# A change to a kernel

A Trainium2 kernel in Tile. Each change is traced through the code before it is run; then its result is given, and at the end why.

## The inputs

From the reference program:

~~~python
D_MODEL = 1024
BATCH = 1
SEQ = 1024
DEPTH = 1
DEC_BATCH = 8
DEC_SEQ = 8
PAST_LEN = 8192
PAGE_SIZE = 128
HEAD_DIM = 128
N_RET_HEADS = 4
N_ML_HEADS = 4
RET_W = N_RET_HEADS * HEAD_DIM
ML_W = N_ML_HEADS * HEAD_DIM
MIX_W = RET_W + ML_W
IN_COLS = 4 * RET_W + 4 * ML_W + 2 * N_ML_HEADS
D_FF = 2816
CONV_W = 3
CHUNK = 128
ROPE_BASE = 10000.0
EPS = 1e-6
M_INIT = -1e30
kernel_name = "retnet_mlstm_parallel_heads_convffn_step"
_drawn_inputs = setup_inputs
def setup_inputs(seed: int = 0) -> dict:
    key = jax.random.key(seed)
    ks = jax.random.split(key, 24)
    f32 = jnp.float32
    nrm = lambda k, shape, s: jax.random.normal(k, shape, f32) * s
    gain = lambda k, shape: 1.0 + 0.05 * jax.random.normal(k, shape, f32)
    f_bias = jnp.linspace(3.0, 6.0, N_ML_HEADS, dtype=f32)
    b_gates = jnp.concatenate([
        nrm(ks[0], (DEPTH, N_ML_HEADS), 0.01),
        f_bias[None] + nrm(ks[1], (DEPTH, N_ML_HEADS), 0.01)], axis=-1)
    return {
        "x_prompt": nrm(ks[2], (BATCH, SEQ, D_MODEL), 1.0),
        "x_sample": nrm(ks[3], (DEC_BATCH, DEC_SEQ, D_MODEL), 1.0),
        "state_ret": nrm(ks[4], (DEPTH, DEC_BATCH, N_RET_HEADS, HEAD_DIM, HEAD_DIM), 0.1),
        "state_mlstm_C": nrm(ks[5], (DEPTH, DEC_BATCH, N_ML_HEADS, HEAD_DIM, HEAD_DIM), 0.1),
        "state_mlstm_n": nrm(ks[6], (DEPTH, DEC_BATCH, N_ML_HEADS, HEAD_DIM), 0.1),
        "state_mlstm_m": nrm(ks[7], (DEPTH, DEC_BATCH, N_ML_HEADS), 1.0),
        "cache_ffn_conv": nrm(ks[8], (DEPTH, DEC_BATCH, CONV_W - 1, 2 * D_FF), 1.0),
        "pre_mix_gain": gain(ks[9], (DEPTH, D_MODEL)),
        "w_in": nrm(ks[10], (DEPTH, D_MODEL, IN_COLS), D_MODEL ** -0.5),
        "b_gates": b_gates,
        "ret_head_gain": gain(ks[11], (DEPTH, RET_W)),
        "mlstm_head_gain": gain(ks[12], (DEPTH, ML_W)),
        "w_out": nrm(ks[13], (DEPTH, MIX_W, D_MODEL), MIX_W ** -0.5),
        "post_mix_gain": gain(ks[14], (DEPTH, D_MODEL)),
        "pre_ffn_gain": gain(ks[15], (DEPTH, D_MODEL)),
        "w_up": nrm(ks[16], (DEPTH, D_MODEL, 2 * D_FF), D_MODEL ** -0.5),
        "conv_w": nrm(ks[17], (DEPTH, CONV_W, 2 * D_FF), CONV_W ** -0.5),
        "conv_b": nrm(ks[18], (DEPTH, 2 * D_FF), 0.02),
        "w_down": nrm(ks[19], (DEPTH, D_FF, D_MODEL), D_FF ** -0.5),
        "post_ffn_gain": gain(ks[20], (DEPTH, D_MODEL)),
    }
def setup_inputs(seed=0):
    import zlib
    import numpy as np
    out = dict(_drawn_inputs(seed))
    spreads = {}
    factors = {'conv_b': 3.383}
    for name, (base, spread) in spreads.items():
        noise = np.random.default_rng([zlib.crc32(name.encode()), seed]).standard_normal(out[name].shape)
        drawn = base * np.exp(spread * noise) if base else spread * noise
        out[name] = __import__('jax').numpy.asarray(drawn.astype(out[name].dtype))
    for name, factor in factors.items():
        out[name] = (out[name] * factor).astype(out[name].dtype)
    return out
~~~

## The kernel

This version passes the check below. Parts that the changes do not touch are left out, as marked.

~~~python
import math
from contextlib import ExitStack, nullcontext
import numpy as np
import concourse.bass as bass
import concourse.tile as tile
from concourse import mybir
from concourse._compat import with_exitstack
F32 = mybir.dt.float32
F32R = mybir.dt.float32r
BF16 = mybir.dt.bfloat16
AF = mybir.ActivationFunctionType
ALU = mybir.AluOpType
P = 128
D = 1024
KT = D // P
LP = 1024
NB = 8
LS = 8
TS = NB * LS
T = LP + TS
CH = 128
NCH = LP // CH
Q = T // 4
BLK = tuple((Q * i, Q) for i in range(4))
PAST = 8192
NH = 4
DFF = 2816
JT = DFF // P
EPS = 1e-6
NEG = -1e30
SCALE = P ** -0.5
KH = JT // 2
HB = 2 * Q
PLAIN = 2
LG = [math.log1p(-(2.0 ** (-5 - h))) for h in range(NH)]
V_PREMIX, V_POSTMIX, V_PREFFN, V_POSTFFN, V_HEAD = 0, 8, 16, 24, 32
V_CW, V_CB, V_BG = 40, 40 + 132, 40 + 176
V_N = V_BG + 2
C_ID, C_BLK, C_RM, C_RMS = 0, 128, 136, 136 + 128
C_RS, C_ZE, C_XI, C_XI2 = C_RMS + 128, C_RMS + 136, C_RMS + 144, C_RMS + 180
C_N = C_XI2 + 36
X_NEG, X_NEGS, X_SEL = 0, 128, 256
X_N = 256 + 1024
G, GW = 4, 32
LEAD = GW - TS // G
def _tables():
    c = np.zeros((P, C_N), np.float64)
    c[:, C_ID:C_ID + P] = np.eye(P)
    i = np.arange(P)
    own = i % GW >= LEAD
    s = np.where(own, i // GW * (TS // G) + i % GW - LEAD, 0)
    up = i[:, None] <= i[None, :]
    same = (s[:, None] // LS == s[None, :] // LS) & own[:, None] & own[None, :]
    ups = same & (s[:, None] <= s[None, :])
    c[:, C_RM:C_RM + P] = up
    c[:, C_RMS:C_RMS + P] = ups
    for h in range(NH):
        lg = LG[h]
        c[:, C_RS + h] = SCALE * np.exp(-(i + 1) * lg)
        c[:, C_RS + NH + h] = SCALE * np.exp(-(s % LS + 1) * lg)
        c[:, C_ZE + h] = SCALE * np.exp((CH - 1 - i) * lg)
        c[:, C_ZE + NH + h] = SCALE * np.exp((LS - 1 - s % LS) * lg)
        xi = np.ones((P, 9))
        xi[:, :8] = np.exp((i + 1) * lg)[:, None]
        xi[:, 8] = np.exp((s % LS + 1) * lg)
        c[:, C_XI + h * 9:C_XI + h * 9 + 9] = xi
        c[:, C_XI2 + h * 9:C_XI2 + h * 9 + 9] = xi * xi
    c[:, C_BLK:C_BLK + 2] = own[:, None] & (s[:, None] // LS % 2 == np.arange(2)[None, :])
    x = np.zeros((P, X_N), np.float64)
    x[:, X_NEG:X_NEG + P] = np.where(up, 0.0, NEG)
    x[:, X_NEGS:X_NEGS + P] = np.where(ups, 0.0, NEG)
    for h in range(NH):
        for j in range(2):
            c0 = X_SEL + (j * NH + h) * P
            x[[64 * j + h, 64 * j + 32 + h], c0:c0 + P] = 1.0
    pos = np.concatenate([np.arange(LP), np.tile(PAST + np.arange(LS), NB)]).astype(np.float32)
# ... lines 77 to 84 left out
def hybrid_layer_kernel(ctx: ExitStack, tc: tile.TileContext, a: dict, o: dict):
    nc = tc.nc
    PSUM = bass.MemoryType.PSUM
    pool = lambda name, **k: ctx.enter_context(tc.tile_pool(name=name, **k))
    def log_exp_tables(after=None):
        with tc.issue_after(after.ins) if after else nullcontext():
            last["tables"] = nc.scalar.preload_act_table_set("natural_log_exp_and_others")
    last = {}
# ... lines 93 to 96 left out
    def slot(i, name, dt=F32R):
        return (bigp if i < 8 else fp).tile([P, 4, 2 * Q], dt, tag=f"x{i}", bufs=1, name=name)
    def quadrants(name, th):
        return [tuple(slot(4 * th + 2 * kh + i, f"{name}{'hl'[i]}_{th}{kh}") for i in range(2)) for kh in range(2)]
    def qcols(b):
        return slice(Q * (b % 2), Q * (b % 2) + Q)
    def flat(name, i, **k):
        t = bigp.tile([P, KT * Q], F32, tag=f"f{i}", name=f"{name}{i}")
        return t.rearrange("p (k n) -> p k n", **k) if k else t
    def bank(p, cols, name, rows=P, dt=F32):
        t = p.tile([P, 512], dt, tag="bank", name=name)
        return t[:rows, :cols]
    def stage_w(src, name):
        st = wp.tile([P, 2 * HB], F32, tag="wst", name=f"st_{name}")[:, :D]
        nc.sync.dma_start(st, src)
        return st
    def split_w(st, name, p=None, tag="w"):
        p = p or wp
        hi = p.tile([P, D], F32R, tag=tag + "hi", name=f"wh_{name}")
        lo = p.tile([P, D], F32R, tag=tag + "lo", name=f"wl_{name}")
        return split_to(st, hi, lo)
    def split_to(x, hi, lo, eng=nc.vector, after=None):
        act, dve = after or (None, None)
        with tc.issue_after(act.ins) if act else nullcontext():
            act = nc.scalar.activation(hi, x, AF.Copy)
        with tc.issue_after(dve.ins) if dve and eng is nc.vector else nullcontext():
            last["split"] = act, eng.tensor_tensor(lo, x, hi.bitcast(F32), ALU.subtract)
        return hi, lo
    def load_w(src, name, p=None, tag="w"):
        return split_w(stage_w(src, name), name, p, tag)
    def idle(n):
        for _ in range(n):
            nc.tensor.matmul(warm, ones, ones, start=True, stop=True)
    def product(ps, w, x, b, k, term):
        u, v = ((w[0], 0), (w[1], 0), (w[0], 1))[term]
        nc.tensor.matmul(ps, u[:, k * P:(k + 1) * P], x[b // 2][k // 4][v][:, k % 4, qcols(b)],
                         start=k == term == 0, stop=k == KT - 1 and term == 2)
    def dense(ps, w, x, b):
        for k in range(KT):
            for term in range(3):
                product(ps, w, x, b, k, term)
# ... lines 138 to 151 left out
    def rstd_small(out, v, w, name, shape):
        l = w.tile(shape, F32, tag="rs_l", name=f"l_{name}")
        with tc.issue_after(last["tables"].ins):
            nc.scalar.activation(l, v, AF.Ln)
        r = w.tile(shape, F32, tag="rs_r", name=f"r_{name}")
        last["exp"] = nc.scalar.activation(r, l, AF.Exp, scale=-0.5)
        t = w.tile(shape, F32, tag="rs_t", name=f"t_{name}")
        nc.scalar.activation(t, r, AF.Square)
        nc.vector.scalar_tensor_tensor(t, t, -0.5, v, ALU.mult, ALU.mult)
        nc.vector.scalar_tensor_tensor(out, t, 1.5, r, ALU.add, ALU.mult)
    vec = cp.tile([P, V_N], F32, name="vec")
    ones = cp.tile([P, P], F32, name="ones")
    nc.vector.memset(ones, 1.0)
    eps = cp.tile([P, 1], F32, name="eps")
    nc.gpsimd.memset(eps, EPS)
    def rstd_block(ssq, out, l, r, name, after=None, held=False):
        n = out.shape[1]
        ps = bank(psB, n, f"ssqb_{name}")
# ... lines 170 to 172 left out
        nc.scalar.activation(l, ps, AF.Ln, scale=1.0 / D, bias=eps)
        nc.vector.tensor_scalar(out, ps, 1.0 / D, EPS, ALU.mult, ALU.add)
        nc.scalar.activation(r, l, AF.Exp, scale=-0.5)
# ... lines 176 to 180 left out
    def gain_split(x, gain, ops, b):
        for k in range(KT):
            g = vec[:, gain + k:gain + k + 1]
            hi, lo = (t[:, k % 4, qcols(b)] for t in ops[k // 4])
            last["hi"] = nc.scalar.activation(hi, x[:, k, :], AF.Copy, scale=g)
            nc.vector.scalar_tensor_tensor(lo, x[:, k, :], g, hi.bitcast(F32), ALU.mult, ALU.subtract)
    def square_sum(x, acc, sq, end=nc.vector):
        for i in range(2):
            with tc.issue_after(last["hi"].ins):
                nc.scalar.activation(sq[i], x[:, 4 * i:4 * i + 4, :], AF.Square)
        s, t = sq
        nc.vector.tensor_tensor(s, s, t, ALU.add)
        nc.vector.tensor_tensor(s[:, :2], s[:, :2], s[:, 2:], ALU.add)
        return end.tensor_tensor(acc, s[:, 0], s[:, 1], ALU.add)
    def xcols(b):
        o0, n = BLK[b]
        return a["x"][:, KT * o0:KT * (o0 + n)].rearrange("p (k n) -> p k n", k=KT)
    mixctx = ExitStack()
    psB = mixctx.enter_context(tc.tile_pool(name="psB", bufs=6, space=PSUM))
    psA = mixctx.enter_context(tc.tile_pool(name="psA", bufs=2, space=PSUM))
    mpool = lambda name, **k: mixctx.enter_context(tc.tile_pool(name=name, **k))
    mp = mpool("mp", bufs=1)
    cst = mp.tile([P, C_RM], F32, name="cst")
    tab = mp.tile([P, 3 * D], F32, name="tab")
    wq = mp.tile([P, 2, 2, 2 * P], F32, name="wq")
    rc = lambda c, n, rows=P: tab[:rows, 2 * T + c - C_RM:2 * T + c - C_RM + n]
    rb = mp.tile([P, T], F32, name="rb")
# ... lines 208 to 210 left out
    def tok(name, rows=P, dt=F32):
        return tokp.tile([P, T], dt, tag="tok", name=name)[:rows, :]
# ... lines 213 to 220 left out
    staged = [wp.tile([P, 2 * HB], F32, tag="wst", name=f"st_in{i}")[:, :D] for i in first]
# ... lines 222 to 236 left out
    wv = [tuple(wp.tile([P, D], F32R, tag="w" + part, name=f"w{part[0]}_in{i}") for part in ("hi", "lo")) for i in first]
    for cols_ in pieces:
        split_to(*(t[:, cols_] for t in (staged[0], *wv[0])))
    sums = [m2.tile([P, NB, 129], F32, tag=t, bufs=1, name=f"sums_{t}").rearrange("p s v -> p (s v)") for t in ("vx", "sb")]
# ... lines 241 to 251 left out
    rcol = mp.tile([P, 9], F32, name="rcol")
    def pre_norm(b):
        o0, n = BLK[b]
        rstd_block(nts[b], rb[:, o0:o0 + n], *(sums[1][:, i * Q:(i + 1) * Q] for i in (1, 2)), f"pm{b}")
        for i in range(2):
            nc.vector.tensor_tensor(rot[i][:, o0:o0 + n], rot[i][:, o0:o0 + n], rb[:, o0:o0 + n], ALU.mult)
    def chunk(t, c):
        if c < NCH:
            return t[:, c * CH:(c + 1) * CH]
        v = t[:, LP - LEAD:]
        return bass.AP(v.tensor, v.offset, [list(v.ap[0]), [TS // G, G], [1, GW]])
    def spread(t):
        return t.rearrange("p (g r) -> p g r", g=G)
    def spread_copy(t, out):
        nc.scalar.activation(spread(out), chunk(t, NCH), AF.Copy)
        return out
    def spread_tile(name):
        return m2.tile([P, NB * 129], F32, tag="vx", bufs=1, name=name)
    def token_norms():
        ps = bank(psB, 9, "rcol")
        rs = spread_copy(rb, spread_tile("sp_rb")[:, :P])
        for c in range(9):
            nc.tensor.matmul(ps[:, c:c + 1], chunk(rb, c) if c < 8 else rs, ident[:, 0:1], start=True, stop=True)
        nc.vector.tensor_copy(rcol, ps)
    idb = mp.tile([P, P], BF16, name="idb")
    negb = mp.tile([P, P], BF16, name="negb")
    vts = [mp.tile([P, 2, 129], F32, name=f"vts{i}") for i in range(3)]
    negsb = mp.tile([P, P], BF16, name="negsb")
    qx = mp.tile([P, G, 2, GW + LS], F32, name="qx")
    nc.gpsimd.memset(qx, 0.0)
    qown = qx[:, :, :, LEAD:LEAD + LS]
    qone = lambda g, e: qx[:, g].rearrange("p e r -> p (e r)")[:, GW * e:GW * (e + 1)]
    sel = mp.tile([100, 2, NH, P], F32R, name="sel")
    gates = []
    def gate_proj():
# ... lines 287 to 290 left out
        w = wp.tile([P, D], F32R, tag="whi", name="w_gates").rearrange("p (k c) -> p k c", k=KT)
        split_to(st[:, :, :64], w[:, :, :64], w[:, :, 64:])
        for b in range(4):
            o0, n = BLK[b]
            ps = bank(psA, n, f"gates{b}")
            for k in range(KT):
                for i, x in enumerate(h[b // 2][k // 4]):
                    nc.tensor.matmul(ps, w[:, k, :], x[:, k % 4, qcols(b)], start=k == i == 0,
                                     stop=k == KT - 1 and i == 1)
            gs = m2.tile([P, Q], F32, tag="sw", name=f"gs{b}")[:64, :n]
            nc.scalar.activation(gs, ps[64:, :], AF.Copy)
            nc.vector.tensor_tensor(gs, gs, ps[:64, :], ALU.add)
            nc.vector.tensor_tensor(fg[:, o0:o0 + n], gs[0:NH, :], rb[0:NH, o0:o0 + n], ALU.mult)
            nc.vector.tensor_tensor(ig[:, o0:o0 + n], gs[32:32 + NH, :], rb[32:32 + NH, o0:o0 + n], ALU.mult)
        nc.scalar.activation(fg, fg, AF.Identity, bias=vec[0:NH, V_BG:V_BG + 1])
        nc.scalar.activation(ig, ig, AF.Identity, bias=vec[0:NH, V_BG + 1:V_BG + 2])
    def gate_consts():
        xst = m2.tile([P, X_SEL], F32, tag="vx", bufs=1, name="xst")
        nc.sync.dma_start(xst, a["cx"][:, :X_SEL])
        xsel = m2.tile([P, X_N - X_SEL], F32, tag="sb", bufs=1, name="xsel")
        nc.sync.dma_start(xsel, a["cx"][:, X_SEL:])
        nc.vector.tensor_copy(idb, ident)
        nc.vector.tensor_copy(negb, xst[:, X_NEG:X_NEG + P])
        for t in vts:
            nc.gpsimd.memset(t[:, :, P:P + 1], 1.0)
        nc.vector.tensor_copy(negsb, xst[:, X_NEGS:X_NEGS + P])
        nc.scalar.activation(sel, xsel[:100, :].rearrange("p (j h c) -> p j h c", j=2, h=NH), AF.Copy)
    uihl = mp.tile([100, T], F32R, name="uihl")
    cols = mp.tile([P, 9, 3 * NH], F32, name="cols")
    small = mp.tile([NH, 4, 16], F32, name="small")
    mst, mend, uend = small[:, 0, :], small[:, 1, :], small[:, 2, :]
    def chunked(r):
        return (r[:, :LP].rearrange("p (c n) -> p c n", c=NCH), r[:, LP:].rearrange("p (c n) -> p c n", c=NB))
    def put_rows(j, r):
        p0 = 64 * j
        nc.scalar.activation(uihl[p0:p0 + NH, :], r, AF.Copy)
        nc.vector.tensor_tensor(uihl[p0 + 32:p0 + 32 + NH, :], r, uihl[p0:p0 + NH, :].bitcast(F32), ALU.subtract)
    def gate_rows():
        fg, ig = gates
        stk = yT[2][:68, 0, :]
        nc.gpsimd.memset(stk, 0.0)
        e = stk[0:NH, :]
        nc.sync.dma_start(mst[:, 8:16], a["m0"])
        nc.scalar.activation(e, fg, AF.Abs)
        nc.scalar.activation(e, e, AF.Exp, scale=-1.0)
        w1 = yT[2][:NH, 1, :]
        nc.vector.tensor_scalar(w1, e, 1.0, None, ALU.add)
        yield
        nc.vector.scalar_tensor_tensor(e, w1, -1.0, e, ALU.add, ALU.subtract)
        yield
        nc.scalar.activation(w1, w1, AF.Ln)
        rw = yT[3][:NH, 1, :]
        last["rows"] = nc.scalar.activation(rw, w1, AF.Exp, scale=-1.0)
        nc.vector.tensor_tensor(e, e, rw, ALU.mult)
        yield
        nc.vector.tensor_tensor(w1, w1, e, ALU.subtract)
        yield
        lf = fg
        nc.vector.scalar_tensor_tensor(lf, fg, 0.0, w1, ALU.min, ALU.subtract)
        yield
        rst = e
# ... lines 352 to 358 left out
        aa = rst
        nc.vector.tensor_tensor(aa, ig, bb, ALU.subtract)
        yield
        nc.vector.memset(mst[:, 0:1], NEG)
        heads_of = lambda r: chunked(r)[1][:, :, 0]
        nc.vector.tensor_tensor(small[:, 3, :8], heads_of(lf), mst[:, 8:16], ALU.add)
        nc.vector.tensor_tensor(heads_of(ig), heads_of(ig), small[:, 3, :8], ALU.max)
        nc.vector.memset(heads_of(lf), NEG)
        mm = rw
        nc.vector.tensor_tensor_scan(mm, lf, ig, NEG, ALU.add, ALU.max)
        yield
        for (src, i0) in zip(chunked(mm), (0, 8)):
            nc.vector.tensor_copy(mend[:, i0:i0 + 8], src[:, :, src.shape[2] - 1])
        nc.vector.tensor_copy(mst[:, 1:8], mend[:, 0:7])
        nc.sync.dma_start(o["m"], mend)
        u = bb
        nc.vector.tensor_tensor(u, bb, mm, ALU.subtract)
        yield
        nc.scalar.activation(stk[64:64 + NH, :], aa, AF.Copy)
        nc.gpsimd.memset(uihl.bitcast(F32), 0.0)
        put_rows(0, u)
        for (src, i0) in zip(chunked(u), (0, 8)):
            nc.vector.tensor_copy(uend[:, i0:i0 + 8], src[:, :, src.shape[2] - 1])
        for (x, col) in ((u, mst), (aa, uend)):
            for (v, i0) in zip(chunked(x), (0, 8)):
                nc.vector.tensor_tensor(v, v, col[:, i0:i0 + 8].unsqueeze(2).broadcast_to([NH, 8, v.shape[2]]), ALU.add)
        yield
        with tc.issue_after(last["tables"].ins):
            nc.scalar.activation(stk[32:32 + NH, :], aa, AF.Exp)
            nc.scalar.activation(stk[0:NH, :], mm, AF.Exp, scale=-1.0)
            nc.scalar.activation(u, u, AF.Exp)
        put_rows(1, u)
        nc.vector.memset(cols, 0.0)
        yield
        for g in range(0, 9, 3):
            ps = bank(psB, 288, f"cols{g}").rearrange("p (i c) -> p i c", i=3)
            for i in range(3):
                c = g + i
                x = chunk(stk, c) if c < 8 else spread_copy(stk, spread_tile("sp_stk")[:68, :P])
                nc.tensor.transpose(ps[:, i, :68], x, ident[:68, :68])
                nc.vector.tensor_copy(cols[:, c, :].rearrange("p (j r) -> p j r", j=3),
                                      ps[:, i, :].rearrange("p (j r) -> p j r", j=3)[:, :, :NH])
    yT = []
    def proj(*jobs, mid=None, done=None, banks=lambda i, b: psA, pair=False):
        ws = [j[2] if len(j) > 2 else load_w(a["wi"][j[0]], f"in{j[0]}") for j in jobs]
        for b in range(4):
            pss = []
            for i, (w, j) in enumerate(zip(ws, jobs)):
                pss.append(bank(banks(i, b), BLK[b][1], f"in{j[0]}_{b}"))
                if b or not pair:
                    dense(pss[-1], w, h, b)
# ... lines 410 to 417 left out
    def evac_copy(t):
        def f(b, ps):
            o0, n = BLK[b]
            nc.scalar.activation(t[:, o0:o0 + n], ps, AF.Copy)
        return f
    def evac_norm(t, scale):
        def f(b, ps):
            o0, n = BLK[b]
            nc.vector.scalar_tensor_tensor(t[:, o0:o0 + n], ps, scale, rb[:, o0:o0 + n], ALU.mult, ALU.mult)
        return f
    def evac_rot(t, name):
        def f(b, ps):
            o0, n = BLK[b]
            sw = m2.tile([P, Q], F32, tag="sw", name=f"sw_{name}{b}")[:, :n]
            nc.scalar.activation(sw[0:64, :], ps[64:128, :], AF.Copy)
            nc.scalar.activation(sw[64:128, :], ps[0:64, :], AF.Copy)
            nc.vector.tensor_tensor(t[:, o0:o0 + n], ps, rot[0][:, o0:o0 + n], ALU.mult)
            nc.vector.tensor_tensor(sw, sw, rot[1][:, o0:o0 + n], ALU.mult)
            nc.vector.tensor_tensor(t[:, o0:o0 + n], t[:, o0:o0 + n], sw, ALU.add)
        return f
    def early_gate(hid):
        def f(b, ps):
            o0, n = BLK[b]
            z = m2.tile([P, Q], F32, tag="sw", name=f"z_{hid}{b}")[:, :n]
            y = yT[hid // 2][:, hid % 2, o0:o0 + n]
            nc.vector.tensor_tensor(z, ps, rb[:, o0:o0 + n], ALU.mult)
            with tc.issue_after(last["rows"].ins):
                last["sigmoid"] = nc.scalar.activation(y, z, AF.Sigmoid)
            nc.vector.tensor_tensor(y, y, z, ALU.mult)
        return f
    def late_gate(hid):
        z = tok(f"z_{hid}")
        def f(b, ps):
            o0, n = BLK[b]
            zb = z[:, o0:o0 + n]
            y = yT[hid // 2][:, hid % 2, o0:o0 + n]
            nc.vector.tensor_tensor(zb, ps, rb[:, o0:o0 + n], ALU.mult)
            with tc.issue_after(last["exp"].ins):
                last["sigmoid"] = nc.scalar.activation(zb, zb, AF.Sigmoid)
            nc.vector.tensor_tensor(y, y, zb, ALU.mult)
        return f
    EARLY = (0, 1, 2, 3)
    turns = {"wq": 0}
    early = []
    def mix_head(hd, ml):
        nm = ("m" if ml else "r") + str(hd)
        hid = hd + (NH if ml else 0)
        W = 129 if ml else P
# ... lines 466 to 476 left out
        else:
# ... lines 478 to 489 left out
            if hd == 0:
# ... lines 491 to 493 left out
                for i in range(NH):
                    proj((12 + i, early_gate(i)), banks=lambda i, b: psB if b % 2 else psA)
                    next(rows)
                    next(wsums)
                log_exp_tables(last["sigmoid"])
                next(rows)
        sb = m2.tile([P, NB, 129], F32, tag="sb", bufs=1, name=f"sb_{nm}")
# ... lines 501 to 503 left out
        dec = m2.tile([P, 16], F32, tag="dec", name=f"dec_{nm}")
        own = []
        def front(cs):
            c0, L = cs[0], len(cs)
            nmc = f"{nm}{c0}"
            px = bank(psB, 512, f"x_{nmc}").rearrange("p (j i n) -> p j i n", j=2, i=2)
            if c0 < 8:
                kc, vc = ([chunk(t, c) for c in cs] for t in (k, v))
            else:
                own.append(spread_tile(f"sp_{nm}"))
                kc, vc = ([spread_copy(t, own[0][:, i * P:(i + 1) * P])] for i, t in enumerate((k, v)))
            for i, c in enumerate(cs):
                nc.tensor.transpose(px[:, 0, i, :], kc[i], ident)
                nc.tensor.transpose(px[:, 1, i, :], vc[i], ident)
            kz = m2.tile([P, 2, P], F32, tag="kz", name=f"kz_{nmc}")
            if ml:
                nc.vector.tensor_tensor(kz[:, :L], px[:, 0, :L, :],
                                        cols[:, c0:c0 + L, NH + hd].unsqueeze(2).broadcast_to([P, L, P]), ALU.mult)
            else:
                zc = C_ZE + hd + (0 if c0 < 8 else NH)
                nc.vector.tensor_scalar(kz[:, :L], px[:, 0, :L, :], rc(zc, 1), None, ALU.mult)
            vt = vts[0]
            vts.append(vts.pop(0))
            for i, c in enumerate(cs):
                nc.scalar.activation(vt[:, i, :P], px[:, 1, i, :], AF.Copy, scale=rcol[:, c:c + 1])
            qs = None
            if ml:
                pb = bank(psB, 512, f"w_{nmc}").rearrange("p (j i n) -> p j i n", j=2, i=2)
                if c0 < 8:
                    u = uihl[:, c0 * CH:(c0 + L) * CH]
                    flat2 = lambda j: pb[:, j].rearrange("p i n -> p (i n)")
                else:
                    u = chunk(uihl, c0)
                    flat2 = lambda j: spread(pb[:, j, 0, :])
                ins = nc.tensor.matmul(flat2(1), sel[:, 1, hd, :], u, start=True, stop=True)
                with tc.issue_after(ins.ins):
                    nc.tensor.matmul(flat2(0), sel[:, 0, hd, :], u, start=True, stop=False)
                wt, qs = (wq[:, turns["wq"] % 2, i].rearrange("p (i n) -> p i n", i=2) for i in range(2))
                turns["wq"] += 1
                for i, c in enumerate(cs):
                    nc.tensor.matmul(pb[:, 0, i, :], idb, negb if c < 8 else negsb, start=False, stop=i == L - 1)
                for i, c in enumerate(cs):
                    nc.scalar.activation(wt[:, i, :], pb[:, 0, i, :], AF.Exp,
                                         bias=cols[:, c, 2 * NH + hd:2 * NH + hd + 1])
                if c0 < 8:
                    nc.vector.tensor_copy(dec[:, c0:c0 + L], pb[:, 1, :, P - 1])
                    qv = q[:, c0 * CH:(c0 + L) * CH].rearrange("p (i n) -> p i n", i=L)
                    nc.vector.tensor_tensor(qs[:, :L, :], qv, pb[:, 1, :L, :], ALU.mult)
                else:
                    nc.vector.tensor_copy(dec[:, 8:16].rearrange("p (g e) -> p g e", g=G),
                                          flat2(1)[:, :, LEAD + LS - 1::LS])
                    nc.vector.tensor_tensor(spread(qs[:, 0, :]), chunk(q, c0), flat2(1), ALU.mult)
            ps = bank(psB, 2 * P, f"s_{nmc}").rearrange("p (i n) -> p i n", i=2)[:, :L, :]
            for i, c in enumerate(cs):
                o_ = ps[:, i, :]
                nc.tensor.matmul(o_ if c < 8 else spread(o_), kc[i], chunk(q, c), start=True, stop=True)
            pt = m2.tile([P, 2, P], F32, tag="pt", name=f"pt_{nmc}")
            if ml:
                nc.vector.tensor_tensor(pt[:, :L, :], ps, wt[:, :L, :], ALU.mult)
            else:
                m = rc(C_RM if c0 < 8 else C_RMS, P).unsqueeze(1).broadcast_to([P, L, P])
                nc.vector.scalar_tensor_tensor(pt[:, :L, :], ps, rc(C_RS + hd + (0 if c0 < 8 else NH), 1), m,
                                               ALU.mult, ALU.mult)
            return kz, vt, qs, pt
        def stats(on, po, i0, L, mv, name):
            nc.scalar.activation(on[:, i0:i0 + L, :W], po, AF.Copy)
            for i in range(i0, i0 + L):
                st = m2.tile([P, 6], F32, tag="bn", name=f"bn_{name}{i}")
                nc.vector.bn_stats(st, on[:, i, :P])
                nc.vector.bn_aggr(mv[:, i, :], st)
        def finish(on, mv, c0, L, name):
            sh = [P, L]
            small = lambda tag: m2.tile([P, 4], F32, tag=tag, name=f"{tag}_{name}")[:, :L]
            vv, A = small("vv"), small("A")
            if ml:
                den, rd = small("den"), small("rd")
                dd = on[:, :L, P]
                nc.vector.scalar_tensor_tensor(den, dd, -1.0, dd, ALU.mult, ALU.max)
                nc.vector.tensor_tensor(den, den, cols[:, c0:c0 + L, hd], ALU.max)
                nc.vector.reciprocal(rd, den)
                nc.vector.tensor_tensor(vv, mv[:, :L, 1], rd, ALU.mult)
# ... lines 585 to 591 left out
            nc.vector.tensor_tensor(A, A, rd, ALU.mult)
            ps = bank(psB, L * P, f"yt_{name}")
            for i in range(L):
                nc.vector.tensor_scalar(on[:, i, :P], on[:, i, :P], mv[:, i, 0:1], A[:, i:i + 1],
                                        ALU.subtract, ALU.mult)
                nc.tensor.transpose(ps[:, i * P:(i + 1) * P], on[:, i, :P], ident)
            y = yT[hid // 2][:, hid % 2, c0 * CH:c0 * CH + L * P if c0 < 8 else T]
            if c0 == 8:
                ps, y = spread(ps)[:, :, LEAD:], spread(y)
# ... lines 601 to 605 left out
        def sample(kz, vt, qs, pt):
# ... lines 607 to 614 left out
            on = m2.tile([P, 4, 129], F32, tag="on", bufs=3, name=f"on_{nm}s")
            mv = m2.tile([P, 4, 2], F32, tag="mv", bufs=3, name=f"mv_{nm}s")
# ... lines 617 to 638 left out
        S = None
        g = math.exp(CH * LG[hd])
        group = {}
        def pair_of(c0, kz, vt, qs, pt):
            nonlocal S
            if c0 % 4 == 0:
                group["on"] = m2.tile([P, 4, 129], F32, tag="on", bufs=3, name=f"on_{nm}{c0}")
                group["mv"] = m2.tile([P, 4, 2], F32, tag="mv", bufs=3, name=f"mv_{nm}{c0}")
# ... lines 647 to 652 left out
            for i in range(2):
# ... lines 654 to 659 left out
                S2 = m2.tile([P, 129], F32, tag="S", bufs=3, name=f"S_{nm}{c}")[:, :W]
# ... lines 661 to 665 left out
                S = S2
# ... lines 667 to 671 left out
        ready = front(order[0])
        for i, cs in enumerate(order):
            cur, ready = ready, front(order[i + 1]) if i + 1 < len(order) else None
            done = sample(*cur) if cs == [8] else pair_of(cs[0], *cur)
            if todo:
                todo()
# ... lines 678 to 683 left out
    sd = dr.tile([JT, P, 4, D // 2], F32, name="sd")
    def weight_sums():
        parts = [(j, c) for j in range(PLAIN, JT) for c in range(2)]
        cols = lambda c: slice(c * 256, c * 256 + 256)
        own = wq.rearrange("p a b n -> p (a b) n")
        free = [tab[:, i * D:(i + 1) * D].rearrange("p (b n) -> p b n", b=4) for i in range(3)]
        def queued(f, *args):
            with tc.issue_after(last["sums"].ins):
                last["sums"] = f(*args)
        def fetch(i, g):
            j, c = parts[i]
            for q in range(2):
                queued(nc.gpsimd.dma_start, g[:, q::2, :], a["wu"][j, q].rearrange("p (b n) -> p b n", b=2)[:, :, cols(c)])
        def stretch(i0, i1, tiles, ahead):
            for i in range(i0, min(i0 + ahead, i1)):
                fetch(i, tiles[(i - i0) % len(tiles)])
            for i in range(i0, i1):
# ... lines 701 to 704 left out
                a11, a22, a12, a21 = (g[:, n, :] for n in range(4))
                for o_, x, y, op in ((a21, a11, a21, ALU.subtract), (a22, a22, a21, ALU.subtract),
                                     (a11, a22, a11, ALU.add), (a12, a12, a22, ALU.subtract)):
                    queued(nc.gpsimd.tensor_tensor, o_, x, y, op)
                queued(nc.gpsimd.dma_start, sd[j][:, :, cols(c)], g)
                if 0 < ahead and i + ahead < i1:
                    fetch(i + ahead, tiles[(i + ahead - i0) % len(tiles)])
# ... lines 712 to 717 left out
    for hd in range(NH):
        mix_head(hd, False)
        if hd == 0:
            gate_consts()
    for _ in rows:
        pass
    for hd in range(NH):
        mix_head(hd, True)
    for _ in wsums:
        pass
    mx = []
    def mix_split(b, after=None):
        if b % 2 == 0:
            mx.append(quadrants("m", b // 2))
        o0, n = BLK[b]
        for k in range(0, KT, 2):
            hi, lo = (t[:, k % 4:k % 4 + 2, qcols(b)] for t in mx[b // 2][k // 4])
            x = yT[k // 2][:, :, o0:o0 + n]
            split_to(x, hi, lo, nc.vector, after)
# ... lines 737 to 740 left out
    def last_gate(b):
        if b in (1, 3):
            wo.append(load_w(a["wo"][b // 2], f"out{b // 2}"))
        if b < 2:
            mix_split(b)
    proj((31, late_gate(7)), done=last_gate)
    log_exp_tables(last["sigmoid"])
    mixctx.close()
    psA = psB = pool("psF", bufs=8, space=PSUM)
    x1d = dr.tile([P, KT * T], F32, name="x1d")
    bd = dr.tile([KH, P, 7 * HB], F32, name="bd")
    BD = {n: i * HB for i, n in enumerate(("B11", "B21", "B22", "T1", "T3", "T4", "T2"))}
    def x1cols(b):
        o0, n = BLK[b]
        return x1d[:, KT * o0:KT * (o0 + n)].rearrange("p (k n) -> p k n", k=KT)
    UW = 2 + LP + 10 * NB
    CW = UW - 2
    fp = pool("fp", bufs=2)
    ttile = lambda name: fp.tile([P, 3 * Q], F32, tag="t", name=name)
    utile = lambda name, i, dt=F32: fp.tile([P, UW], dt, tag="Ux"[i % 2], name=name)
    wtag = [2]
    def wtile():
        wtag[0] += 1
        return (wp, "w") if wtag[0] % 4 in (1, 2) else (fp, "d")
# ... lines 765 to 805 left out
        def first():
            for kh in range(2):
                x = slot(6 + kh, f"xr{kh}_{b}", F32).rearrange("p k n -> p (k n)") if b == 3 else utile(f"xr{kh}_{b}", 1)
                x = x[:, :4 * Q].rearrange("p (k n) -> p k n", k=4)
                nc.sync.dma_start(x, xcols(b)[:, 4 * kh:4 * kh + 4, :])
                xr.append(x)
            st["r"] = t[1]
            rstd_block(t[0], t[1], t[2], t[0], f"po{b}", last.get("fill"))
        def residual(kh):
            m = quarter(kh, b)
            nc.vector.tensor_tensor(m, m, st["r"].unsqueeze(1).broadcast_to([P, 4, Q]), ALU.mult)
            (nc.gpsimd if kh and b == 3 else nc.vector).tensor_tensor(m, m, xr[kh], ALU.add)
            nc.scalar.activation(xr[kh], m, AF.Square)
            nc.sync.dma_start(x1cols(b)[:, 4 * kh:4 * kh + 4, :], m)
            nc.vector.tensor_tensor(xr[kh][:, :2], xr[kh][:, :2], xr[kh][:, 2:], ALU.add)
        def scale():
            nc.vector.tensor_tensor(xr[0][:, :2], xr[0][:, :2], xr[1][:, :2], ALU.add)
            nc.vector.tensor_tensor(xr[0][:, 0], xr[0][:, 0], xr[0][:, 1], ALU.add)
            rstd_block(xr[0][:, 0], t[1], t[2], t[0], f"pf{b}", last.get("fill"))
            for k in range(KT):
                m = quarter(k // 4, b)[:, k % 4, :]
                last["scale"] = nc.vector.scalar_tensor_tensor(m, m, vec[:, V_PREFFN + k:V_PREFFN + k + 1], st["r"],
                                                               ALU.mult, ALU.mult)
        return [first, lambda: residual(0), lambda: residual(1), scale]
    X = {}
    def split(name, i, x, eng=nc.vector):
        split_to(x, *(t[:, :, qcols(i)] for t in X[name]), eng, (last["sq"], last["acc"]))
    def operands(name, s0):
        X[name] = [slot(s0 + i, f"{name}{'hl'[i]}") for i in range(2)]
    def combine():
        q = [{(kh, th): mo[kh][th][:, :, qcols(i)] for kh in range(2) for th in range(2)} for i in range(2)]
        with tc.issue_after(last["scale"].ins):
            for o_, x, y in (((0, 0), (0, 1), (0, 0)), ((0, 1), (1, 1), (0, 1)),
                             ((1, 1), (1, 1), (0, 0)), ((1, 0), (1, 0), (1, 1))):
                for v in q:
                    nc.vector.tensor_tensor(v[o_], v[x], v[y], ALU.subtract)
    def first_half(i):
        for kh, name in enumerate(("B1", "B2")):
            if i == 0:
                operands(name, 2 * kh)
            split(name, i, mo[kh][0][:, :, qcols(i)])
    def second_half(i):
        for kh, name in enumerate(("B4", "B3")):
            if i == 0:
                operands(name, 10 - 2 * kh)
            split(name, i, mo[kh][1][:, :, qcols(i)])
# ... lines 852 to 857 left out
    cache = fp.tile([P, 2 * JT, 9, 2], F32, bufs=1, name="cache")
    nc.sync.dma_start(cache, a["cache"].rearrange("p (j s t) -> p j s t", j=2 * JT, s=9))
    seq = lambda v: v.rearrange("p (s t) -> p s t", s=NB)
    def weight_prep(j):
        plain = j < PLAIN
        ws = {}
        def parts(i, x, *names):
            p, tag = wtile()
            n = len(names) * D // 2
            hi = p.tile([P, D], F32R, tag=tag + "hi", name=f"wh_up{j}_{i}")[:, :n]
            lo = p.tile([P, D], F32R, tag=tag + "lo", name=f"wl_up{j}_{i}")[:, :n]
            split_to(x, hi, lo, nc.vector, (last["sq"], last["acc"]) if i in (1, 2) or j == 1 else None)
            for c, name in enumerate(names):
                cols = slice(c * D // 2, (c + 1) * D // 2)
                ws[name] = hi[:, cols], lo[:, cols]
# ... lines 873 to 882 left out
        st = fp.tile([P, D // 2], F32, tag="s1", bufs=1, name=f"st_up{j}_3")
# ... lines 884 to 886 left out
    def half(U, th, i):
        b = 2 * th + i
        o0 = BLK[b][0]
        if b < 3:
            return [(U[:, 2 + o0:2 + o0 + Q], lambda v: v)]
        n1 = LP - o0
        return [(U[:, 2 + o0:2 + LP], lambda v: v[:, :n1]),
                (seq(U[:, 2 + LP:UW])[:, :, 2:], lambda v: seq(v[:, n1:]))]
    def up_products(j, ws):
        rows = []
        def begin():
            for c, jt in (("g", j), ("v", JT + j)):
                U = utile(f"U{c}{j}", j)
                nc.gpsimd.memset(U[:, 0:2], 0.0)
                nc.gpsimd.tensor_copy(seq(U[:, 2 + LP:UW])[:, :, 0:2], cache[:, jt, 1:, :])
                rows.append(U)
            return rows
        first = lambda i: half(rows[1], 0, i)[0][0]
        def add(U, th, i, ps, x=None):
            for o_, c in half(U, th, i):
                nc.vector.tensor_tensor(o_, o_ if x is None else c(x), c(ps), ALU.add)
        def add_s4(i, ps):
            for (o_, c), (x, _) in zip(half(rows[0], 1, i), half(rows[1], 1, i)):
                nc.vector.tensor_tensor(o_, x, c(ps), ALU.add)
        def add_s3(i, ps):
            add(rows[1], 1, i, ps)
            add(rows[1], 0, i, ps)
# ... lines 914 to 922 left out
        def product(name, i):
            xn, evac = prods[name]
            (wh, wl), (xh, xl) = ws[name], X[xn]
            ps = bank(psA, Q, f"up{j}_{name}{i}")
            for k in range(4):
                c, n = slice(k * P, (k + 1) * P), qcols(i)
                nc.tensor.matmul(ps, wh[:, c], xh[:, k, n], start=k == 0, stop=False)
                nc.tensor.matmul(ps, wh[:, c], xl[:, k, n], start=False, stop=False)
                nc.tensor.matmul(ps, wl[:, c], xh[:, k, n], start=False, stop=k == 3)
            return lambda: evac(i, ps)
        return product, begin
    def conv(U, C, jt):
        nc.gpsimd.tensor_copy(cache[:, jt, 0, :], U[:, LP:LP + 2])
        nc.gpsimd.tensor_copy(cache[:, jt, 1:, :], seq(U[:, 2 + LP:UW])[:, :, LS:])
        cw = lambda i: vec[:, V_CW + 44 * i + jt:V_CW + 44 * i + jt + 1]
        own = seq(U[:, 2 + LP:UW])
        for c, u in ((C[:, :LP], lambda i: U[:, i:i + LP]), (seq(C[:, LP:]), lambda i: own[:, :, i:i + LS])):
            nc.scalar.activation(c, u(2), AF.Identity, scale=cw(2), bias=vec[:, V_CB + jt:V_CB + jt + 1])
            for i in (1, 0):
                nc.vector.scalar_tensor_tensor(c, u(i), cw(i), c, ALU.mult, ALU.add)
    def convs(j, ug, uv):
        conv(ug, cs_[:, 0, :], j)
        last["gelu"] = nc.scalar.activation(cs_[:, 0, :], cs_[:, 0, :], AF.Gelu_apprx_tanh)
        conv(uv, cs_[:, 1, :], JT + j)
# ... lines 947 to 960 left out
    def plain(j, ws, rows, b):
        ops = [X[n] for n in (("B1", "B2") if b < 2 else ("B4", "B3"))]
        for U, wn in zip(rows, (("A11", "A12"), ("A21", "A22"))):
            ps = bank(psA, Q, f"up{j}_{wn[0]}{b}")
            for h, ((wh, wl), (xh, xl)) in enumerate(zip((ws[n] for n in wn), ops)):
                for k in range(4):
                    c, n = slice(k * P, (k + 1) * P), qcols(b)
                    nc.tensor.matmul(ps, wh[:, c], xh[:, k, n], start=h == 0 and k == 0, stop=False)
                    nc.tensor.matmul(ps, wh[:, c], xl[:, k, n], start=False, stop=False)
                    last["fill"] = nc.tensor.matmul(ps, wl[:, c], xh[:, k, n], start=False, stop=h == 1 and k == 3)
            for o_, c in half(U, b // 2, b % 2):
                nc.scalar.activation(o_, c(ps), AF.Copy)
    sums = {"T1": mo[0][0], "T3": mo[0][1], "T2": mo[1][1]}
    firsts = []
    def begin_plain(j):
        ws = next(weight_prep(j))
        firsts.append((j, ws, up_products(j, ws)[1]()))
# ... lines 978 to 999 left out
    def difference(name, s0):
        operands(name, s0)
        for i in range(2):
            split(name, i, sums[name][:, :, qcols(i)])
# ... lines 1004 to 1012 left out
    X["T4"] = [bigp.tile([P, 4, 2 * Q], F32R, tag=f"f{i}", name=f"T4{'hl'[i]}") for i in range(2)]
# ... lines 1014 to 1035 left out
    SEQ = (("A11", "B11"), ("A12", "B21"), ("S3", "T3"), ("S2", "T2"), ("S1", "T1"), ("S4", "B22"), ("A22", "T4"))
    PLACE = {"A11": 0, "A21": 512, "A12": 1024, "A22": 1536, "S1": 0, "S3": 512, "S4": 1024, "S2": 512}
    LAST = len(SEQ) - 1
    SLOTS = (0, 1, 2, 3, 4, 5, 10, 11, 8, 9, 6)
    raw = [slot(i, f"wd{p}", F32).rearrange("p k n -> p (k n)") for p, i in enumerate(SLOTS)]
    ring_a = [p.tile([P, D], F32R, tag=tag, name=f"ra_{tag}{i}")
              for p, tags in ((wp, ("whi", "wlo")), (fp, ("dhi", "dlo"))) for i in range(2) for tag in tags]
    ring_b = [wp.tile([P, 2 * HB], F32R, tag="wst", name=f"rb{i}") for i in range(2)]
# ... lines 1044 to 1049 left out
    def halves(x, hi, lo):
        nc.scalar.activation(hi, x, AF.Copy)
        nc.vector.tensor_tensor(lo, x, hi.bitcast(F32), ALU.subtract)
        return hi, lo
# ... lines 1054 to 1056 left out
    def load_quad(name, p):
        c = PLACE[name] % D
        with tc.issue_after(last["rb"].ins):
            nc.sync.dma_start(quad(p, name), a["wd"][2 * p + PLACE[name] // D, :, c:c + 512])
# ... lines 1061 to 1087 left out
        ps = range(2 * p, min(2 * p + 2, KH))
# ... lines 1089 to 1097 left out
    def ready(consumed):
        while state["next"] < min(consumed + 8, steps):
            prep(state["next"])
            state["next"] += 1
        while state["late"] < min(consumed + 8 - LAST * KH, KH):
            prep_a(LAST, state["late"])
            state["late"] += 1
    ps = {}
    def mm(q, k, i, m):
        wh, wl = A[q, k]
        ah, al = B[q, k, i] if q == LAST else (t[:, qcols(i)] for t in B[q, k])
        ms = slice(m * P, (m + 1) * P)
        if k == 0:
            ps[i, m] = bank(psB, Q, f"dn{q}_{m}_{i}")
        t = ps[i, m]
        nc.tensor.matmul(t, wh[:, ms], ah, start=k == 0, stop=False)
        nc.tensor.matmul(t, wh[:, ms], al, start=False, stop=False)
        last["dn"] = nc.tensor.matmul(t, wl[:, ms], ah, start=False, stop=k == KH - 1)
    t_acc = [ttile(f"facc_sq{i}") for i in range(2)]
    acc = [t_acc[b // 2][:, b % 2 * Q:(b % 2 + 1) * Q] for b in range(4)]
    begun = set()
    def sumsq(b, m, apart=False):
        t = facc[b][:, m, :]
        sq = acc[b] if b not in begun else t_acc[b // 2][:, 2 * Q:]
        nc.scalar.activation(sq, t, AF.Square)
        if apart:
            acc[b] = [acc[b], sq]
        elif b in begun:
            last["sums"] = nc.vector.tensor_tensor(acc[b], acc[b], sq, ALU.add)
        begun.add(b)
        nc.scalar.activation(t, t, AF.Copy, scale=vec[:, V_POSTFFN + m:V_POSTFFN + m + 1])
# ... lines 1129 to 1165 left out
    def load_x1(b):
        x1[b] = slot(SLOTS[2 + b], f"x1r_{b}", F32).rearrange("p k n -> p (k n)").rearrange("p (k n) -> p k n", k=KT)
        nc.sync.dma_start(x1[b], x1cols(b))
        if b % 2 == 0:
            t = slot(SLOTS[6 + b // 2], f"fin{b}", F32).rearrange("p k n -> p (k n)")
            for i in range(2):
                fin[b + i] = t[:, 2 * i * Q:(2 * i + 1) * Q], t[:, (2 * i + 1) * Q:2 * (i + 1) * Q]
    def norm_rows(b):
        rms[b] = rstd_block(acc[b], *fin[b], acc[b][0] if b == 1 else acc[b], f"fin{b}",
                            last["dn"] if b != 1 else None, held=True)
# ... lines 1176 to 1207 left out
_OUTS = {
# ... lines 1209 to 1249 left out
    cs = r["cs"].reshape(NH, P, NB, P)
# ... lines 1251 to 1259 left out
def kernel(**inputs):
# ... lines 1261 to 1264 left out
    for name, v in _layout(inputs).items():
        arrays[f"in_{name}"] = v
        a[name] = nc.dram_tensor(f"in_{name}", v.shape, F32, kind="ExternalInput").ap()
    for name, shape in _OUTS.items():
        o[name] = nc.dram_tensor(f"out_{name}", shape, F32, kind="ExternalOutput").ap()
# ... lines 1270 to 1274 left out
~~~

## The check

Each version is built for the chip and then run in the instruction-level simulator with its race detector on. The run must end, and the outputs must be finite and agree with the reference within bounds. A version can fail by a data race, a semaphore race, a deadlock, NaN or inf, wrong values, a read of memory that it has not written, or a refusal by the build. The simulator fills memory that was never written with NaN and refuses most reads of bytes that still belong to an earlier tile. Tile gives a tile its slot at its first write; tiles of one tag take their slots in the order in which the code first writes them, while other ready work may be reordered; a deadlock over slots is found when the kernel is built. The race detector takes semaphore waits and drains, with what follows from them, as order. Queue order serves between TensorE's matmuls and transposes, except in the row-tile case below; on another engine it does not order a compute instruction's write after an earlier compute instruction's read, whatever the distance. It also counts as data races, when nothing orders them, two engines on one PSUM bank and 32-partition quadrant, reads included; two matmuls from different row tiles of one tiling mode into one bank and quadrant; and two Pool instructions in which different Q7 cores both read or both write the same 16 partitions, the cores being counted from each operand's start partition. A wait on an engine's compute instruction covers its earlier compute instructions. Most reads of SBUF or PSUM bytes last written under another tensor's name are refused, padding included.

## Change 1, to the kernel above

~~~diff
--- before.py
+++ after.py
@@ -39,7 +39,7 @@
 C_ID, C_BLK, C_RM, C_RMS = 0, 128, 136, 136 + 128
 C_RS, C_ZE, C_XI, C_XI2 = C_RMS + 128, C_RMS + 136, C_RMS + 144, C_RMS + 180
 C_N = C_XI2 + 36
-X_NEG, X_NEGS, X_SEL = 0, 128, 256
+X_UP, X_NEGS, X_SEL = 0, 128, 256
 X_N = 256 + 1024
 G, GW = 4, 32
 LEAD = GW - TS // G
@@ -67,7 +67,7 @@
         c[:, C_XI2 + h * 9:C_XI2 + h * 9 + 9] = xi * xi
     c[:, C_BLK:C_BLK + 2] = own[:, None] & (s[:, None] // LS % 2 == np.arange(2)[None, :])
     x = np.zeros((P, X_N), np.float64)
-    x[:, X_NEG:X_NEG + P] = np.where(up, 0.0, NEG)
+    x[:, X_UP:X_UP + P] = up
     x[:, X_NEGS:X_NEGS + P] = np.where(ups, 0.0, NEG)
     for h in range(NH):
         for j in range(2):
@@ -274,7 +274,7 @@
             nc.tensor.matmul(ps[:, c:c + 1], chunk(rb, c) if c < 8 else rs, ident[:, 0:1], start=True, stop=True)
         nc.vector.tensor_copy(rcol, ps)
     idb = mp.tile([P, P], BF16, name="idb")
-    negb = mp.tile([P, P], BF16, name="negb")
+    upb = mp.tile([P, P], BF16, name="upb")
     vts = [mp.tile([P, 2, 129], F32, name=f"vts{i}") for i in range(3)]
     negsb = mp.tile([P, P], BF16, name="negsb")
     qx = mp.tile([P, G, 2, GW + LS], F32, name="qx")
@@ -310,21 +310,22 @@
         xsel = m2.tile([P, X_N - X_SEL], F32, tag="sb", bufs=1, name="xsel")
         nc.sync.dma_start(xsel, a["cx"][:, X_SEL:])
         nc.vector.tensor_copy(idb, ident)
-        nc.vector.tensor_copy(negb, xst[:, X_NEG:X_NEG + P])
+        nc.vector.tensor_copy(upb, xst[:, X_UP:X_UP + P])
         for t in vts:
             nc.gpsimd.memset(t[:, :, P:P + 1], 1.0)
         nc.vector.tensor_copy(negsb, xst[:, X_NEGS:X_NEGS + P])
         nc.scalar.activation(sel, xsel[:100, :].rearrange("p (j h c) -> p j h c", j=2, h=NH), AF.Copy)
-    uihl = mp.tile([100, T], F32R, name="uihl")
+    uihl = mp.tile([100, T + 8], F32R, name="uihl")
+    mcol = mp.tile([P, NH, 8], F32, name="mcol")
     cols = mp.tile([P, 9, 3 * NH], F32, name="cols")
     small = mp.tile([NH, 4, 16], F32, name="small")
     mst, mend, uend = small[:, 0, :], small[:, 1, :], small[:, 2, :]
     def chunked(r):
         return (r[:, :LP].rearrange("p (c n) -> p c n", c=NCH), r[:, LP:].rearrange("p (c n) -> p c n", c=NB))
-    def put_rows(j, r):
-        p0 = 64 * j
-        nc.scalar.activation(uihl[p0:p0 + NH, :], r, AF.Copy)
-        nc.vector.tensor_tensor(uihl[p0 + 32:p0 + 32 + NH, :], r, uihl[p0:p0 + NH, :].bitcast(F32), ALU.subtract)
+    def put_rows(j, r, c0=0):
+        p0, c = 64 * j, slice(c0, c0 + r.shape[1])
+        nc.scalar.activation(uihl[p0:p0 + NH, c], r, AF.Copy)
+        nc.vector.tensor_tensor(uihl[p0 + 32:p0 + 32 + NH, c], r, uihl[p0:p0 + NH, c].bitcast(F32), ALU.subtract)
     def gate_rows():
         fg, ig = gates
         stk = yT[2][:68, 0, :]
@@ -377,6 +378,7 @@
         nc.scalar.activation(stk[64:64 + NH, :], aa, AF.Copy)
         nc.gpsimd.memset(uihl.bitcast(F32), 0.0)
         put_rows(0, u)
+        put_rows(0, mst[:, :8], T)
         for (src, i0) in zip(chunked(u), (0, 8)):
             nc.vector.tensor_copy(uend[:, i0:i0 + 8], src[:, :, src.shape[2] - 1])
         for (x, col) in ((u, mst), (aa, uend)):
@@ -387,7 +389,7 @@
             nc.scalar.activation(stk[32:32 + NH, :], aa, AF.Exp)
             nc.scalar.activation(stk[0:NH, :], mm, AF.Exp, scale=-1.0)
             nc.scalar.activation(u, u, AF.Exp)
-        put_rows(1, u)
+        put_rows(1, u[:, LP:], LP)
         nc.vector.memset(cols, 0.0)
         yield
         for g in range(0, 9, 3):
@@ -529,27 +531,30 @@
             qs = None
             if ml:
                 pb = bank(psB, 512, f"w_{nmc}").rearrange("p (j i n) -> p j i n", j=2, i=2)
+                wt, qs = (wq[:, turns["wq"] % 2, i].rearrange("p (i n) -> p i n", i=2) for i in range(2))
+                turns["wq"] += 1
                 if c0 < 8:
-                    u = uihl[:, c0 * CH:(c0 + L) * CH]
-                    flat2 = lambda j: pb[:, j].rearrange("p i n -> p (i n)")
+                    nc.tensor.matmul(pb[:, 0].rearrange("p i n -> p (i n)"), sel[:, 0, hd, :],
+                                     uihl[:, c0 * CH:(c0 + L) * CH], start=True, stop=True)
+                    for i, c in enumerate(cs):
+                        nc.scalar.activation(wt[:, i, :], pb[:, 0, i, :], AF.Exp,
+                                             bias=cols[:, c, 2 * NH + hd:2 * NH + hd + 1])
+                    for i, c in enumerate(cs):
+                        nc.scalar.activation(qs[:, i, :], pb[:, 0, i, :], AF.Exp, bias=mcol[:, hd, c:c + 1])
+                    nc.vector.scalar_tensor_tensor(wt, wt, 2.0, upb.unsqueeze(1).broadcast_to([P, L, P]),
+                                                   ALU.min, ALU.mult)
+                    nc.vector.tensor_copy(dec[:, c0:c0 + L], qs[:, :, P - 1])
+                    qv = q[:, c0 * CH:(c0 + L) * CH].rearrange("p (i n) -> p i n", i=L)
+                    nc.vector.tensor_tensor(qs, qs, qv, ALU.mult)
                 else:
                     u = chunk(uihl, c0)
                     flat2 = lambda j: spread(pb[:, j, 0, :])
-                ins = nc.tensor.matmul(flat2(1), sel[:, 1, hd, :], u, start=True, stop=True)
-                with tc.issue_after(ins.ins):
-                    nc.tensor.matmul(flat2(0), sel[:, 0, hd, :], u, start=True, stop=False)
-                wt, qs = (wq[:, turns["wq"] % 2, i].rearrange("p (i n) -> p i n", i=2) for i in range(2))
-                turns["wq"] += 1
-                for i, c in enumerate(cs):
-                    nc.tensor.matmul(pb[:, 0, i, :], idb, negb if c < 8 else negsb, start=False, stop=i == L - 1)
-                for i, c in enumerate(cs):
-                    nc.scalar.activation(wt[:, i, :], pb[:, 0, i, :], AF.Exp,
-                                         bias=cols[:, c, 2 * NH + hd:2 * NH + hd + 1])
-                if c0 < 8:
-                    nc.vector.tensor_copy(dec[:, c0:c0 + L], pb[:, 1, :, P - 1])
-                    qv = q[:, c0 * CH:(c0 + L) * CH].rearrange("p (i n) -> p i n", i=L)
-                    nc.vector.tensor_tensor(qs[:, :L, :], qv, pb[:, 1, :L, :], ALU.mult)
-                else:
+                    ins = nc.tensor.matmul(flat2(1), sel[:, 1, hd, :], u, start=True, stop=True)
+                    with tc.issue_after(ins.ins):
+                        nc.tensor.matmul(flat2(0), sel[:, 0, hd, :], u, start=True, stop=False)
+                    nc.tensor.matmul(pb[:, 0, 0, :], idb, negsb, start=False, stop=True)
+                    nc.scalar.activation(wt[:, 0, :], pb[:, 0, 0, :], AF.Exp,
+                                         bias=cols[:, c0, 2 * NH + hd:2 * NH + hd + 1])
                     nc.vector.tensor_copy(dec[:, 8:16].rearrange("p (g e) -> p g e", g=G),
                                           flat2(1)[:, :, LEAD + LS - 1::LS])
                     nc.vector.tensor_tensor(spread(qs[:, 0, :]), chunk(q, c0), flat2(1), ALU.mult)
@@ -721,6 +726,10 @@
             gate_consts()
     for _ in rows:
         pass
+    ps = bank(psB, NH * 8, "mcol").rearrange("p (h c) -> p h c", h=NH)
+    for i in range(NH):
+        nc.tensor.matmul(ps[:, i, :], sel[:, 0, i, :], uihl[:, T:], start=True, stop=True)
+    nc.vector.tensor_copy(mcol, ps)
     for hd in range(NH):
         mix_head(hd, True)
     for _ in wsums:
~~~

### Trace

1. The hunks in order.
   - Constants: `X_NEG` becomes `X_UP`, still column 0 of the `cx` table.
   - `_tables`: that block now holds `up` (0/1), where it held 0/NEG.
   - `negb` becomes `upb`, BF16 [128,128] in pool `mp`.
   - `gate_consts`: `upb` is copied from `xst[:, X_UP:X_UP + P]`.
   - `uihl` grows from T to T + 8 columns. `mcol` [128,4,8] F32 is new in `mp`. `put_rows` gains a column offset.
   - `gate_rows`: a new `put_rows(0, mst[:, :8], T)`. The second group is now written for columns LP..T only.
   - `front`, c0 < 8: one matmul into `pb[:, 0]`, two sets of Exp, a clamp-and-mask, `dec` from `qs`. For c0 = 8 the old route stays.
   - Top level: one `psB` bank "mcol", four matmuls, a copy to `mcol`.

2. Names and space. `negb` and `X_NEG` have no other printed use. `upb` has the size of `negb`; `uihl` grows by 32 bytes per partition and `mcol` is 4·8·4 = 128 bytes. The growth is small, so no sum is formed.

3. Shapes of `put_rows`. For `put_rows(0, u)`, `r.shape[1]` is T = 1088, so the slice is 0..1088. For `mst[:, :8]` at c0 = T it is 1088..1096, the last column of `uihl` being 1095. For `u[:, LP:]` it is 1024..1088. The vector subtract reads `r` at partitions 0..3 and `uihl[p0:p0 + NH, c]`. For j = 0 both inputs start in quadrant 0. For j = 1 they start at partitions 0 and 64, a pairing the Trainium skill's VectorE page warns about. Does the shorter call alter that? The operands keep their start partitions, and Tile makes later vector instructions that could hang with such an instruction wait for it. Closed by the start partitions.

4. Who writes `uihl[:, T:]` on all 100 rows? `nc.gpsimd.memset(uihl.bitcast(F32), 0.0)` covers the widened tile. Then rows 0..3 get the high part of `mst` and rows 32..35 the low part; the rest stays zero. `mst` itself: `nc.vector.memset(mst[:, 0:1], NEG)` and `nc.vector.tensor_copy(mst[:, 1:8], mend[:, 0:7])` both stand before the call. The following loop only reads `mst`. All eight columns are written, under their own names.

5. Group 1 over columns 0..1023 is now zero. Who still reads it? Only `sel[:, 1, hd, :]` with `chunk(uihl, c0)` for c0 = 8. With LEAD = 32 − 16 = 16, that view starts at 1008 and has groups at 1008, 1024, 1040, 1056, each 32 wide, ending at 1088. Columns 1008..1023 now give 0 where an exponential stood. They fall in the lead part of group 0. The mask marks lead positions not own, and the `dec` copy takes `LEAD + LS - 1::LS`, that is 23 and 31, columns 1031 and 1039 of `uihl` for group 0. Both were written by `put_rows(1, ...)`. The readers in `sample` are left out, but a zero there is finite and written. The view takes its partition step from `v.ap[0]`, so the wider row is carried along.

6. The `mcol` block. `for _ in rows: pass` has exhausted the generator, and `gate_consts` wrote `sel` during the retention heads. lhsT `sel[:, 0, i, :]` is [100,128], rhs is [100,8], both F32R; the output is `ps[:, i, :]`, eight fp32 columns at 32-byte steps. All four use `start=True`. Does a later start destroy an earlier result? The Trainium skill's PSUM page says first_mm clears bits over the bank, not data, and none of the four accumulates afterwards. The copy reads exactly these 32 columns. The bank comes from `psB`, which still has six slots, and is released after one copy. `front` later asks the same pool for three banks in succession, but the four matmuls and the copy wait for none of them, so no new holding cycle appears.

7. The name `ps` is now bound early in the outer function. The later `ps = {}` rebinds it before `mm` can run, and the printed helpers bind their own `ps`. No clash.

8. Values in `mcol`. Row h of `sel[:, 0, h]` is one at partitions h and 32 + h, so the product is high + low of the chunk-start maximum, on every partition. Column 0 is −1e30 for every head; the other heads enter with weight zero and finite values, so no NaN arises.

9. `front`, first trip c0 = 0, L = 2. `pb[:, 0]` flattened is 256 columns and the moving operand is `uihl[:, 0:256]`. `start=True, stop=True` closes the group and no mask matmul follows. `wt[:, i]` is the exponential of u_t + a_s with u_t = bb_t − mm_t. For s ≤ t the exponent is at most about 0, since mm_t is the running maximum, so `min 2.0` never bites.

10. For s > t the exponent can be positive: the negated log forget gates from t + 1 to s, plus ig_s − mm_t. With forget biases 3 to 6 and unit-sized gate noise, a softplus near 0.08 at bias 3 summed over 127 steps is about 10, plus a few from the input gate. That is exp of about 15, finite and far from 88. Then `min` gives at most 2 and `upb` multiplies by 0. Orientation: `up` is `i[:, None] <= i[None, :]`, partition s against column t, the same orientation in which NEG stood before.

11. `qs` is the exponential of bb_t − mm_t + mst_c. The old code put `u + mst` through Exp and then the high/low split; this is the same quantity. For c = 0 the bias is −1e30, so the result is 0, as before. Middle trip c0 = 4: `mcol[:, hd, 4:5]` and `5:6`; last pair c0 = 6: columns 6 and 7 of 8. In range.

12. Order inside the trip. `dec[:, c0:c0 + L]` is copied from `qs[:, :, P - 1]` before `nc.vector.tensor_tensor(qs, qs, qv, ALU.mult)` overwrites it. The two stand in that order in the code, and Tile tracks the write-after-read on the tile, so `dec` holds the pure decay. ScalarE alone reads `pb` in this branch, so no second reader meets the bank.

13. Operand legality. `scalar_tensor_tensor(wt, wt, 2.0, upb..., ALU.min, ALU.mult)` reads F32 and BF16 from SBUF, both at partition 0. The VectorE pages describe stream elements converted to fp32 on load by their own dtype, and `upb` repeats by a zero step on a free dimension. 0 and 1 are exact in BF16. The instruction works in place on identical patterns. The bias `mcol[:, hd, c:c + 1]` is [128,1] F32. `unsqueeze` on a whole tile is a small builder question; whole tiles already take `rearrange` and `bitcast`.

14. `wq` reuse. `wt` and `qs` are the same halves as before, alternating by `turns["wq"]`; only the first writer of `qs` moves from VectorE to ScalarE. The waits follow from the accesses, so the moved writer gets its own. The added Exp stands directly after the existing Exp and uses the same function, so the table set is the same.

15. The c0 = 8 branch: group-1 matmul, group-0 matmul with `start=True, stop=False`, the mask with `stop=True`, then Exp on `wt[:, 0, :]`. With L = 1 these match the old loop instruction for instruction.

16. Weighing: `gate_rows`, `pair_of` and `sample` are partly left out, and nothing printed in them conflicts. The riskiest new access is the mixed-dtype clamp-and-mask on unmasked exponentials, closed by the finite bound of step 10 and by `ALU.min` before the 0/1 multiply. No fault was found, so the forecast is that the version passes.

Verdict before the run: it passes the check (chance of passing: 87 in 100).

### Result

The version passed the check. It also gave the right result on a Trainium2 chip.

## Why change 1 passed

A near version read memory that it had not written, or went out of bounds:

~~~text
RuntimeError: Attempt to read data for sbuf tensor sel_249 (id: 43) accessed memory that's uninitialized
~~~

From that version to this one:

~~~diff
--- before.py
+++ after.py
@@ -392,8 +392,4 @@
         put_rows(1, u[:, LP:], LP)
         nc.vector.memset(cols, 0.0)
-        ps = bank(psB, NH * 8, "mcol").rearrange("p (h c) -> p h c", h=NH)
-        for i in range(NH):
-            nc.tensor.matmul(ps[:, i, :], sel[:, 0, i, :], uihl[:, T:], start=True, stop=True)
-        nc.vector.tensor_copy(mcol, ps)
         yield
         for g in range(0, 9, 3):
@@ -731,4 +727,8 @@
     for _ in rows:
         pass
+    ps = bank(psB, NH * 8, "mcol").rearrange("p (h c) -> p h c", h=NH)
+    for i in range(NH):
+        nc.tensor.matmul(ps[:, i, :], sel[:, 0, i, :], uihl[:, T:], start=True, stop=True)
+    nc.vector.tensor_copy(mcol, ps)
     for hd in range(NH):
         mix_head(hd, True)
~~~

The new matmuls read `sel[:, 0, i, :]`, and `sel` gets its bytes from one line in `gate_consts`: `nc.scalar.activation(sel, xsel[:100, :]...`. That call stands in the retention loop, after `mix_head(0, False)` returns: `if hd == 0: gate_consts()`. The place of the four matmuls therefore decides the result.

In the passing version they follow `for _ in rows: pass`. By then the retention loop has ended, so `gate_consts` has been traced and `sel` written. The generator is also exhausted, so `uihl[:, T:]` holds `put_rows(0, mst[:, :8], T)`.

The near version had the same four matmuls inside `gate_rows`, after `nc.vector.memset(cols, 0.0)` and before a `yield`. The generator is advanced inside `mix_head`, with `next(rows)` under `if hd == 0:` and with `next(rows, None)` in the loop over `order`. Its message names `sel_249` as uninitialized, so that stretch was traced before `gate_consts` had run. Tile derives dependencies from accesses in code order; a read written ahead of the only write gets no wait on it. That rule comes from the code and Tile's access tracking, and the message confirms the unwritten read. Which `next(rows)` reached it is not printed in full.

The value path also held: `ALU.min` with 2.0 and the 0/1 `upb` replace the additive mask for the chunks with c0 < 8; that the exponentials are finite rests on step 10's estimate.

The trace in hindsight. The forecast was right. Step 6 decided it: `rows` exhausted, `gate_consts` run, so `sel` and `uihl[:, T:]` are written before the matmuls. It did not note that an earlier place would fail.

Step 2 holds: outside the hunks `negb` and `X_NEG` have no printed use, and `negb if c < 8 else negsb` is a line the diff removes. Step 5's "Only" is too narrow: the group-0 matmuls with `sel[:, 0, hd, :]` take all 100 rows of `uihl`, so they read the zeroed group 1 too, with weight zero.

The other recounted numbers hold: LEAD 16, groups from 1008 to 1088, `dec` at 1031 and 1039, `mcol` 128 bytes.

Step 10's size of about 15 is an estimate. The pass settles the doubts about the mixed F32/BF16 operands and `unsqueeze` on a tile for the build, and the chip run confirms the result there. Steps 5 and 16 left `sample` and `pair_of` open.

To carry over. When a change adds a read of a constant tile from inside a generator that other code advances, find where the tile's only writer is called and check that it is traced before the `next` that reaches the read.
